# Sublayer turnover reworked: last output tile's x·y term, first normalised tile, weight split placement and row broadcasts

A Trainium2 kernel in raw Bass, reviewed for correctness before it was run.

## The reference

~~~python
import math
import jax, jax.numpy as jnp
from jax import lax
import numpy as np
D_MODEL = 1024
BATCH = 1
SEQ = 128
DEPTH = 2
DEC_BATCH = 1
DEC_SEQ = 256
PAST_LEN = 128
GRID_W = 64
N_EVEN = (DEPTH + 1) // 2
N_ODD = DEPTH // 2
D_A = D_MODEL // 2
D_B = D_MODEL - D_A
A_HEADS = 4
A_DK = D_A // A_HEADS
A_DV = D_A // A_HEADS
B_HEADS = 8
B_DH = D_B // B_HEADS
NA_ROWS = 8
NA_COLS = 16
CHUNK = 32
Q_BLOCK = 128
CONV_W = 3
D_FF = ((8 * D_MODEL // 3 + 127) // 128) * 128
N_MOD = 9
AB_IN = 5 * D_A + 3 * D_B
EPS = 1e-6
LB_MAX = 1.0 - 1e-4
kernel_name = "hybrid_hgrn2_natten_shortconv_diffusion_step"
def rmsnorm(x, g):
    xf = x.astype(jnp.float32)
    y = xf * lax.rsqrt(jnp.mean(xf * xf, axis=-1, keepdims=True) + EPS)
    return (y * g.astype(jnp.float32)).astype(x.dtype)
def adaln(cond, w, b):
    return (jax.nn.silu(cond) @ w + b)[:, None, :]
def mod_chunk(mod, i):
    return mod[..., i * D_MODEL:(i + 1) * D_MODEL]
def pre_norm(x, mod, j, g):
    return rmsnorm(x, g) * (1 + mod_chunk(mod, 3 * j + 1)) + mod_chunk(mod, 3 * j)
def post_residual(x, out, mod, j, g, w):
    return x + w * mod_chunk(mod, 3 * j + 2) * rmsnorm(out, g)
def swiglu(h, w_in, w_out):
    gate, up = jnp.split(h @ w_in, 2, axis=-1)
    return (jax.nn.silu(gate) * up) @ w_out
def hgrn2_lower_bounds(a_lb):
    p = jax.nn.softmax(a_lb.astype(jnp.float32), axis=0)
    return jnp.clip(jnp.cumsum(p, axis=0) - p[0], 0.0, LB_MAX)
def hgrn2_forget(z, lb):
    f = lb + (1.0 - lb) * jax.nn.sigmoid(z)
    log_f = jnp.maximum(jnp.log1p(-lb) + jax.nn.log_sigmoid(z), jnp.log(jnp.maximum(f, 1e-30)))
    k = (1.0 - lb) * jax.nn.sigmoid(-z)
    return log_f, k
def chunk_scan(q, k, v, log_f, s0):
    Bn, L, H, _ = q.shape
    n = L // CHUNK
    def chunks(t):
        return t.reshape(Bn, n, CHUNK, H, t.shape[-1]).transpose(1, 0, 3, 2, 4)
    causal = jnp.tril(jnp.ones((CHUNK, CHUNK), dtype=bool))[:, :, None]
    def step(S, blk):
        qc, kc, vc, gc = blk
        b = jnp.cumsum(gc, axis=2)
        diff = jnp.where(causal, b[:, :, :, None, :] - b[:, :, None, :, :], -jnp.inf)
        decay = jnp.exp(diff)
        att = jnp.einsum('bhtk,bhsk,bhtsk->bhts', qc, kc, decay)
        o = jnp.einsum('bhts,bhsv->bhtv', att, vc) + jnp.einsum('bhtk,bhkv->bhtv', qc * jnp.exp(b), S)
        b_end = b[:, :, -1:, :]
        S = (jnp.exp(b_end[:, :, 0, :])[..., None] * S
             + jnp.einsum('bhsk,bhsv->bhkv', kc * jnp.exp(b_end - b), vc))
        return S, o
    S, o = lax.scan(step, s0, (chunks(q), chunks(k), chunks(v), chunks(log_f)))
    return o.transpose(1, 0, 3, 2, 4).reshape(Bn, L, H, -1), S
def hgrn2_mixer(a_q, a_ffw, a_fbw, a_i, a_g, lb, gnorm, s0):
    Bn, L, _ = a_q.shape
    def heads(t):
        return t.astype(jnp.float32).reshape(Bn, L, A_HEADS, -1)
    q, v = heads(a_q), heads(a_i)
    logf_f, k_f = hgrn2_forget(heads(a_ffw), lb[0].reshape(A_HEADS, A_DK))
    logf_b, k_b = hgrn2_forget(heads(a_fbw), lb[1].reshape(A_HEADS, A_DK))
    o_f, s_f = chunk_scan(q, k_f, v, logf_f, s0[:, 0])
    def flip(t):
        return jnp.flip(t, axis=1)
    o_b, s_b = chunk_scan(flip(q), flip(k_b), flip(v), flip(logf_b), s0[:, 1])
    o = rmsnorm(o_f + flip(o_b), gnorm).reshape(Bn, L, D_A)
    o = o * jax.nn.silu(a_g.astype(jnp.float32))
    return o.astype(a_q.dtype), jnp.stack([s_f, s_b], axis=1)
def na_heads(t):
    Bn, L, _ = t.shape
    return t.reshape(Bn, L, B_HEADS, B_DH).transpose(0, 2, 1, 3)
def context_attention(q, k, v):
    Bn, H, L, dh = q.shape
    nb = L // Q_BLOCK
    scale = 1.0 / math.sqrt(dh)
    qb = q.reshape(Bn, H, nb, Q_BLOCK, dh).transpose(2, 0, 1, 3, 4)
    def blk(qi):
        s = jnp.einsum('bhqd,bhkd->bhqk', qi, k).astype(jnp.float32) * scale
        p = jax.nn.softmax(s, axis=-1).astype(v.dtype)
        return jnp.einsum('bhqk,bhkd->bhqd', p, v)
    o = lax.map(blk, qb)
    return o.transpose(1, 2, 0, 3, 4).reshape(Bn, H, L, dh)
def neighbourhood_attention(q, k, v, ck, cv, rpb):
    Bn, H, L, dh = q.shape
    rows = L // GRID_W
    wr = min(NA_ROWS, rows)
    scale = 1.0 / math.sqrt(dh)
    r = jnp.arange(rows)
    key_rows = jnp.clip(r - wr // 2, 0, rows - wr)[:, None] + jnp.arange(wr)[None, :]
    col = jnp.arange(GRID_W)
    c0 = jnp.clip(col - NA_COLS // 2, 0, GRID_W - NA_COLS)
    col_ok = (col[None, :] >= c0[:, None]) & (col[None, :] < c0[:, None] + NA_COLS)
    qg = q.reshape(Bn, H, rows, GRID_W, dh)
    kg = k.reshape(Bn, H, rows, GRID_W, dh)[:, :, key_rows]
    vg = v.reshape(Bn, H, rows, GRID_W, dh)[:, :, key_rows]
    s_loc = jnp.einsum('bhrqd,bhrjkd->bhrqjk', qg, kg).astype(jnp.float32) * scale
    r_idx = (key_rows - r[:, None] + NA_ROWS - 1)[:, None, :, None]
    c_idx = jnp.clip(col[None, :] - col[:, None], -(NA_COLS - 1), NA_COLS - 1) + NA_COLS - 1
    bias = rpb.astype(jnp.float32)[:, r_idx, c_idx[None, :, None, :]]
    s_loc = jnp.where(col_ok[:, None, :], s_loc + bias[None], -jnp.inf)
    s_loc = s_loc.reshape(Bn, H, rows, GRID_W, wr * GRID_W)
    s_ctx = jnp.einsum('bhrqd,bhcd->bhrqc', qg, ck).astype(jnp.float32) * scale
    p = jax.nn.softmax(jnp.concatenate([s_loc, s_ctx], axis=-1), axis=-1)
    p_loc = p[..., :wr * GRID_W].reshape(Bn, H, rows, GRID_W, wr, GRID_W).astype(v.dtype)
    p_ctx = p[..., wr * GRID_W:].astype(v.dtype)
    o = (jnp.einsum('bhrqjk,bhrjkd->bhrqd', p_loc, vg)
         + jnp.einsum('bhrqc,bhcd->bhrqd', p_ctx, cv))
    return o.reshape(Bn, H, L, dh)
def split_even(p):
    idx = [D_A, 2 * D_A, 3 * D_A, 4 * D_A, 5 * D_A, 5 * D_A + D_B, 5 * D_A + 2 * D_B]
    return jnp.split(p, idx, axis=-1)
def even_mixer_context(h, w_in, w_out, lb, gnorm):
    Bn, L, _ = h.shape
    a_q, a_ff, a_fb, a_i, a_g, b_q, b_k, b_v = split_even(h @ w_in)
    s0 = jnp.zeros((Bn, 2, A_HEADS, A_DK, A_DV), jnp.float32)
    o_a, s_fin = hgrn2_mixer(a_q, a_ff, a_fb, a_i, a_g, lb, gnorm, s0)
    q, k, v = na_heads(b_q), na_heads(b_k), na_heads(b_v)
    o_b = context_attention(q, k, v).transpose(0, 2, 1, 3).reshape(Bn, L, D_B)
    out = jnp.concatenate([o_a, o_b], axis=-1) @ w_out
    return out, s_fin, k, v
def even_mixer_latent(h, w_in, w_out, lb, gnorm, rpb, s_ctx, k_ctx, v_ctx):
    Bn, L, _ = h.shape
    a_q, a_ff, a_fb, a_i, a_g, b_q, b_k, b_v = split_even(h @ w_in)
    o_a, _ = hgrn2_mixer(a_q, a_ff, a_fb, a_i, a_g, lb, gnorm, s_ctx.astype(jnp.float32))
    o_b = neighbourhood_attention(na_heads(b_q), na_heads(b_k), na_heads(b_v), k_ctx, v_ctx, rpb)
    o_b = o_b.transpose(0, 2, 1, 3).reshape(Bn, L, D_B)
    return jnp.concatenate([o_a, o_b], axis=-1) @ w_out
def conv_mixer(h, w_in, conv_w, w_out):
    L = h.shape[1]
    b_gate, c_gate, xin = jnp.split(h @ w_in, 3, axis=-1)
    u = jnp.pad(c_gate * xin, ((0, 0), (CONV_W // 2, CONV_W // 2), (0, 0)))
    y = sum(conv_w[j] * u[:, j:j + L] for j in range(CONV_W))
    return (b_gate * y) @ w_out
def setup_inputs(seed: int = 0) -> dict:
    key = jax.random.key(seed)
    ks = jax.random.split(key, 24)
    D = D_MODEL
    def nrm(k, shape, s):
        return jax.random.normal(k, shape, jnp.float32) * s
    return {
        'x_prompt': nrm(ks[0], (BATCH, SEQ, D), 1.0),
        'x_sample': nrm(ks[1], (DEC_BATCH, DEC_SEQ, D), 1.0),
        'c': nrm(ks[2], (DEC_BATCH, D), 1.0),
        'state_hgrn': nrm(ks[3], (DEC_BATCH, N_EVEN, 2, A_HEADS, A_DK, A_DV), 0.5),
        'cache_k': nrm(ks[4], (DEC_BATCH, N_EVEN, B_HEADS, PAST_LEN, B_DH), 1.0),
        'cache_v': nrm(ks[5], (DEC_BATCH, N_EVEN, B_HEADS, PAST_LEN, B_DH), 1.0),
        'c_ctx': nrm(ks[6], (D,), 1.0),
        'mod_w': nrm(ks[7], (DEPTH, D, N_MOD * D), D ** -0.5),
        'mod_b': nrm(ks[8], (DEPTH, N_MOD * D), 0.02),
        'norm_pre': 1.0 + nrm(ks[9], (DEPTH, 3, D), 0.02),
        'norm_post': 1.0 + nrm(ks[10], (DEPTH, 3, D), 0.02),
        'ffn_w_in': nrm(ks[11], (DEPTH, 2, D, 2 * D_FF), D ** -0.5),
        'ffn_w_out': nrm(ks[12], (DEPTH, 2, D_FF, D), D_FF ** -0.5),
        'ab_w_in': nrm(ks[13], (N_EVEN, D, AB_IN), D ** -0.5),
        'ab_w_out': nrm(ks[14], (N_EVEN, D_A + D_B, D), (D_A + D_B) ** -0.5),
        'a_lb': nrm(ks[15], (N_EVEN, 2, D_A), 1.0),
        'a_gnorm': 1.0 + nrm(ks[16], (N_EVEN, A_DV), 0.02),
        'b_rpb': nrm(ks[17], (N_EVEN, B_HEADS, 2 * NA_ROWS - 1, 2 * NA_COLS - 1), 0.1),
        'cv_w_in': nrm(ks[18], (N_ODD, D, 3 * D), D ** -0.5),
        'cv_conv': nrm(ks[19], (N_ODD, CONV_W, D), CONV_W ** -0.5),
        'cv_w_out': nrm(ks[20], (N_ODD, D, D), D ** -0.5),
    }
def reference(x_prompt, x_sample, c, state_hgrn, cache_k, cache_v, c_ctx, mod_w, mod_b,
              norm_pre, norm_post, ffn_w_in, ffn_w_out, ab_w_in, ab_w_out, a_lb, a_gnorm,
              b_rpb, cv_w_in, cv_conv, cv_w_out):
    lb_all = hgrn2_lower_bounds(a_lb)
    xp, xs = x_prompt, x_sample
    new_s, new_k, new_v = [], [], []
    for l in range(DEPTH):
        mod_p = adaln(c_ctx[None, :], mod_w[l], mod_b[l])
        mod_s = adaln(c, mod_w[l], mod_b[l])
        xp = post_residual(xp, swiglu(pre_norm(xp, mod_p, 0, norm_pre[l, 0]), ffn_w_in[l, 0], ffn_w_out[l, 0]),
                           mod_p, 0, norm_post[l, 0], 0.5)
        xs = post_residual(xs, swiglu(pre_norm(xs, mod_s, 0, norm_pre[l, 0]), ffn_w_in[l, 0], ffn_w_out[l, 0]),
                           mod_s, 0, norm_post[l, 0], 0.5)
        hp = pre_norm(xp, mod_p, 1, norm_pre[l, 1])
        hs = pre_norm(xs, mod_s, 1, norm_pre[l, 1])
        j = l // 2
        if l % 2 == 0:
            op, s_fin, k_ctx, v_ctx = even_mixer_context(hp, ab_w_in[j], ab_w_out[j], lb_all[j], a_gnorm[j])
            new_s.append(s_fin)
            new_k.append(k_ctx)
            new_v.append(v_ctx)
            os_ = even_mixer_latent(hs, ab_w_in[j], ab_w_out[j], lb_all[j], a_gnorm[j], b_rpb[j],
                                    state_hgrn[:, j], cache_k[:, j], cache_v[:, j])
        else:
            op = conv_mixer(hp, cv_w_in[j], cv_conv[j], cv_w_out[j])
            os_ = conv_mixer(hs, cv_w_in[j], cv_conv[j], cv_w_out[j])
        xp = post_residual(xp, op, mod_p, 1, norm_post[l, 1], 1.0)
        xs = post_residual(xs, os_, mod_s, 1, norm_post[l, 1], 1.0)
        xp = post_residual(xp, swiglu(pre_norm(xp, mod_p, 2, norm_pre[l, 2]), ffn_w_in[l, 1], ffn_w_out[l, 1]),
                           mod_p, 2, norm_post[l, 2], 0.5)
        xs = post_residual(xs, swiglu(pre_norm(xs, mod_s, 2, norm_pre[l, 2]), ffn_w_in[l, 1], ffn_w_out[l, 1]),
                           mod_s, 2, norm_post[l, 2], 0.5)
    state_hgrn_new = jnp.stack(new_s, axis=1)
    cache_k_new = jnp.stack(new_k, axis=1)
    cache_v_new = jnp.stack(new_v, axis=1)
    return (xp, xs, state_hgrn_new, cache_k_new, cache_v_new)
_drawn_inputs = setup_inputs
def setup_inputs(seed=0):
    import zlib
    import numpy as np
    out = dict(_drawn_inputs(seed))
    spreads = {}
    factors = {'norm_post': 2.95, 'a_gnorm': 4.979, 'b_rpb': 5.025}
    for name, (base, spread) in spreads.items():
        noise = np.random.default_rng([zlib.crc32(name.encode()), seed]).standard_normal(out[name].shape)
        drawn = base * np.exp(spread * noise) if base else spread * noise
        out[name] = __import__('jax').numpy.asarray(drawn.astype(out[name].dtype))
    for name, factor in factors.items():
        out[name] = (out[name] * factor).astype(out[name].dtype)
    return out
~~~

## The kernel before

This version passed the check below.

Parts that the change does not touch are left out, as marked.

~~~python
from contextlib import ExitStack
import numpy as np
import concourse.bass as bass
from concourse import mybir
P = 128
D_MODEL, SEQ, DEC_SEQ, DEPTH = 1024, 128, 256, 2
NT = SEQ + DEC_SEQ
GROUPS = ((0, SEQ), (SEQ, NT))
KD = D_MODEL // P
D_FF = 2816
KF = D_FF // P
D_A = D_MODEL // 2
HEADS_A, HEADS_B, DH = 4, 8, 64
AB_IN = 8 * D_A
GRID_W, NA_COLS, NA_ROWS, ROWS = 64, 16, 8, DEC_SEQ // 64
RPB_W, RPB_H = 2 * NA_COLS - 1, 2 * NA_ROWS - 1
TOKS = NT // P
UNITS = HEADS_A * TOKS
EPS = 1e-6
LB_MAX = 1.0 - 1e-4
LEVELS = 7
PADDED = NT + 3
RING = 6
SUM_COLS = 44
NEG = -1e30
# ... lines 26 to 28 left out
ALU = mybir.AluOpType
ACT = mybir.ActivationFunctionType
AX = mybir.AxisListType
PAR_MOD, PAR_PRE, PAR_POST, PAR_CONV, PAR_LB, PAR_GN, PAR_COND = 0, 144, 192, 240, 264, 272, 273
PAR_ROWS = 289
SUBLAYERS = (("ffn", 0), ("even", 0), ("ffn", 1), ("ffn", 2), ("odd", 0), ("ffn", 3))
HALF = (0.5, 1.0, 0.5, 0.5, 1.0, 0.5)
BETWEEN = ("modB", "modD", "modE", "modH", "modJ")
MOD_GROUPS = {"mod0": 2, "modA": 4, "modB": 1, "modC": 1, "modD": 1, "modF": 3, "modE": 1, "modG": 3, "modH": 1,
              "modJ": 1}
SUMMED = {0: "modA", 2: "modF", 3: "modG"}
SUMMED_OUT = (0, 1, 3, 4, 6, 7)
SUMMED_IN = 10
ROWS_OUT = {1: 4, 3: 5, 6: 6, 9: 7}
COLS_OUT = {n + 1: k for n, k in ROWS_OUT.items()}
# ... lines 44 to 54 left out
OPEN_BANK = (7, 6, 4, 7)
MOD_BANK = {6: 6, 7: 5, 8: 6, 12: 6, 16: 6, 17: 6}
IN_SLOTS = {"ffn": 22, "even": 16, "odd": 12}
OUT_SLOTS = {"ffn": 12, "even": 4, "odd": 4}
# ... lines 59 to 114 left out
def trunk(nc, x_prompt, x_sample, c, state_hgrn, cache_k, cache_v, c_ctx, mod_w, mod_b, norm_pre, norm_post,
# ... lines 116 to 120 left out
    with ctx:
        def sb(name, shape, dt=F32):
            return ctx.enter_context(nc.sbuf_tensor(name, shape, dt))
        def sem(name):
            return ctx.enter_context(nc.semaphore(name))
        X = sb("X", [P, KD, NT])
        RAW = sb("RAW", [P, RING, 8, 256])
        WH = sb("WH", [P, 4, 8, P], F32R)
        WL = sb("WL", [P, 4, 8, P], F32R)
        TT = sb("TT", [P, 4, NT])
        SQ = sb("SQ", [P, 2, NT])
        with nc.sbuf_tensor("BELOW_KPL", [P, 512], F32):
            with nc.sbuf_tensor("KPL", [P, 4, P], F32R) as KPL:
                pass
        SUMS = sb("SUMS", [P, 3 * NT])
        ACC, ROOT, RSTD = (SUMS[:, i * NT:(i + 1) * NT] for i in range(3))
        IDENT = sb("IDENT", [P, P])
        ONES = sb("ONES", [P, P])
        LMASK = sb("LMASK", [P, LEVELS, P], I32)
        WINDOW = sb("WINDOW", [P, GRID_W])
        PAR = sb("PAR", [P, NT])
        COND = sb("COND", [P, KD, 32])
        ROWS = sb("ROWS", [P, 256])
        MOD = sb("MOD", [P, 144, 2])
        CA = sb("CA", [P, 6, KD, 2])
        CC = sb("CC", [P, 6, KD, 2])
        LBT = sb("LBT", [P, 4, 8])
        SMALL = sb("SMALL", [P, 3, 4])
        STAT = sb("STAT", [P, 8, TOKS])
        EPSC = sb("EPSC", [P, 16])[:, 0:1]
        with nc.sbuf_tensor("OUTF", [P, KD, NT], F32) as OUTF:
            with nc.sbuf_tensor("PARTS", [P, 1024], F32) as PARTS:
                pass
        HH = sb("HH", [P, KD, NT], F32R)
        HL = sb("HL", [P, KD, NT], F32R)
        MIX_WORDS = 17152
        with nc.sbuf_tensor("AH", [P, KF, NT], F32R) as AH:
            with nc.sbuf_tensor("AL", [P, KF, NT], F32R) as AL:
                pass
        with ExitStack() as over_mix:
            def under(name, *shape):
                return over_mix.enter_context(nc.sbuf_tensor(name, [P, *shape], F32R))
            BQH, BKH = under("BQH", 4, NT), under("BKH", 4, NT)
            under("BELOW_KPH", 4 * NT + 384)
            KPH = under("KPH", 4, P)
            under("BELOW_BQL", 512 + 5 * 4 * NT)
            BQL, BKL = under("BQL", 4, NT), under("BKL", 4, NT)
        MIX = sb("MIX", [P, MIX_WORDS])
        W7 = sb("W7", [P, 2, 2, SUM_COLS])
        PICK = sb("PICK", [P, 33])
# ... lines 171 to 180 left out
        BQ, BK, BV = mix(0, 4, NT), mix(W15, 4, NT), mix(2 * W15, TOKS, 512)
        BIAS = [mix(3 * W15, 6, GRID_W), mix(AT0_BIAS, 6, GRID_W)]
        CV = mix(3 * W15 + 896, HEADS_B, DH)
        KP = SUMS[:, 0:512].rearrange("p (a b) -> p a b", a=4)
        STRIP_W = 5 * RPB_W + GRID_W
        STRIP = [ROWS[:, 0:STRIP_W], TT[:, 3, 0:STRIP_W]]
        SQ_ODD = SUMS[:, 0:2 * NT].rearrange("p (a b) -> p a b", a=2)
        AT0 = 3 * W15 + 1408
        QF, KFW, FF, FB, KBW, V, G = (mix(AT0 + i * W15, 4, NT) for i in range(7))
        VT = mix(AT0 + 5 * W15, TOKS, 512)
        CKR = TT[:, :, :].rearrange("p a b -> p (a b)")[:, 0:512]
        QB = BK
        ATT = mix(2 * W15, UNITS, P)
        ST = mix(3 * W15 + 384, 8, P)
        OUTM = mix(AT0 + 2 * W15, KD, NT)
        KS = G.rearrange("p h n -> p (h n)").rearrange("p (u t) -> p u t", u=UNITS)
        KJ = TT[:, :, :].rearrange("p a b -> p (a b)")
        KTOK = TT[:, :, :].rearrange("p a b -> p (a b)")[:, 0:1024].rearrange("p (h j t) -> p h j t", h=2, j=4)
        KOUT = SQ[:, :, :].rearrange("p a b -> p (a b)")[:, 0:512]
        CB, CG = mix(0, KD, PADDED), mix(KD * PADDED, KD, PADDED)
        U = mix(2 * KD * PADDED, 2, PADDED)
        Y = mix((2 * KD + 2) * PADDED, PADDED)
        OUTC = mix((2 * KD + 3) * PADDED + 1, KD, NT)
        XS = mix(0, TOKS, D_MODEL)
        XSQ = mix(TOKS * D_MODEL, TOKS, D_MODEL)
        PS = TT[:, 0:1, :].rearrange("p a (t n) -> p (a t) n", t=3)
        bank = [ctx.enter_context(nc.psum_tensor(f"bank{i}", [P, 512], F32)) for i in range(8)]
# ... lines 208 to 232 left out
        y_scaled = sem("y_scaled")
        stat_done = sem("stat_done")
        sum_step = sem("sum_step")
        row_bcast = sem("row_bcast")
        root_done = sem("root_done")
        rstd_done = sem("rstd_done")
        h_scaled = sem("h_scaled")
        h_full = sem("h_full")
        h_hi = sem("h_hi")
        h_ready = sem("h_ready")
        silu_done = sem("silu_done")
        gated = sem("gated")
        act_hi = sem("act_hi")
        act_ready = sem("act_ready")
        out_sq = sem("out_sq")
        out_done = sem("out_done")
        out_sqy = sem("out_sqy")
        sq_added = sem("sq_added")
        y_added = sem("y_added")
# ... lines 252 to 294 left out
        AB_ORDER = [10, 11, 12, 13, 14, 15, 2, 3, 4, 5, 0, 1, 6, 7, 8, 9]
        def used(st, n, b):
            return 4 + 2 * (stages[st]["m"] + n) + b + 1
        def split_act(e, st, jj, nk, i=0):
# ... lines 299 to 301 left out
            for b in range(2):
                def half(b=b):
                    if b == 0:
                        e.wait_ge(raw_landed[p], (i + uses + 1) * 16)
                    e.wait_ge(half_used, i * 12 + (2 * m + b + 1))
                    e.activation(WH[:, (2 * m + b) % 4, 0:nk, :], RAW[:, p, 0:nk, b * P:(b + 1) * P],
                                 ACT.Copy).then_inc(half_hi, 1)
                yield_b.append(half)
            return yield_b
        def split_dve(e, st, jj, nk, i=0):
            out = []
            p, _ = ring_at(st, jj)
            m = stages[st]["m"] + jj
            for b in range(2):
                def half(b=b):
                    k = (2 * m + b) % 4
                    e.wait_ge(half_hi, i * 12 + (2 * m + b + 1))
                    e.tensor_tensor(WL[:, k, 0:nk, :], RAW[:, p, 0:nk, b * P:(b + 1) * P],
                                    WH[:, k, 0:nk, :].bitcast(F32), ALU.subtract).then_inc(half_ready, 1)
                out.append(half)
            return out
# ... lines 323 to 337 left out
        def pe_half(e, st, jj, xh, xl, nk, out, first, last, i=0, steps=None):
            H = 2 * stages[st]["m"] + jj
            e.wait_ge(half_ready, i * 12 + (H + 1))
            k = H % 4
            for kk in steps or range(nk):
# ... lines 343 to 345 left out
            if not steps or steps[-1] == nk - 1:
                mm.then_inc(half_used, 1)
        def pe_four(e, st, outs, order, high_ready, ready, tail):
            H = 2 * stages[st]["m"]
            kh = [(H + b) % 4 for b in range(4)]
            high_ready(order[0])
            for b in range(4):
                e.wait_ge(half_ready, H + b + 1)
                e.matmul(outs[b], WH[:, kh[b], order[0], :], HH[:, order[0], :], start=True, stop=False)
                e.matmul(outs[b], WL[:, kh[b], order[0], :], HH[:, order[0], :], start=False, stop=False)
# ... lines 356 to 368 left out
            for b in range(4):
                for kk in order[len(order) - tail:]:
# ... lines 371 to 373 left out
                    mm = e.matmul(outs[b], WL[:, kh[b], kk, :], HH[:, kk, :], start=False, stop=last)
                mm.then_inc(half_used, 1)
            yield
        def cols3(t):
            return t[:, 0:NT]
        def rows_of(n):
# ... lines 380 to 415 left out
        def _(sp):
# ... lines 417 to 419 left out
            def wait_ring(g):
                if g >= RING:
                    kind, count = freed[g - RING]
                    if kind == "split":
                        sp.wait_ge(half_ready, 2 * count)
                    elif kind == "sum":
                        sp.wait_ge(mod_step, 16 * count)
# ... lines 427 to 439 left out
        def _(pool):
            pool.memset(ONES[:], 1.0)
            pool.memset(COND[:], 0.0)
            pool.memset(W7[:], 1.0)
            pool.memset(PICK[:], 0.0).then_inc(pick_set, 1)
            pool.wait_ge(pick_set, 1)
            pool.memset(PICK[:, 1:2], 1.0)
            pool.memset(EPSC[:], EPS).then_inc(const_set, 1)
            def first_splits(st):
                pool.wait_ge(half_ready, 2 * stages[st]["m"])
                for n in range(2):
                    for half in split_dve(pool, st, n, 8):
                        half()
            def half_low(st):
                pool.wait_ge(half_ready, 2 * stages[st]["m"] + 3)
                split_dve(pool, st, 1, 8)[1]()
            first_splits("in0")
            pool.dma_start(LMASK[:], level_masks).then_inc(masks_landed, 16)
            pool.dma_start(WINDOW[:], window_mask).then_inc(masks_landed, 16)
            half_low("in1")
            pool.wait_ge(masks_landed, 16 * 2)
            pool.wait_ge(h_ready, 16)
            pool.dma_start(CKR, cache_k[0, 0].rearrange("h t d -> t h d")).then_inc(ctx_landed, 16)
            pool.dma_start(CV, cache_v[0, 0].rearrange("h t d -> t h d")).then_inc(ctx_landed, 16)
            def bias_load(h):
                for j in range(2):
                    off = h * RPB_H * RPB_W + (5 - j) * RPB_W + NA_COLS - 1 - (GRID_W - 1)
                    pool.dma_start(STRIP[h % 2][64 * j:64 * j + 64], bass.AP(
                        tensor=b_rpb.tensor, offset=b_rpb.offset + off,
                        ap=[[1, GRID_W], [1, STRIP_W]])).then_inc(bias_landed[h % 2], 16)
            pool.wait_ge(kout_turned, 1)
            pool.wait_ge(mod_turned, turned_before(first_group("modC")) + 1)
            bias_load(0)
            bias_load(1)
            for h in range(HEADS_B):
                pool.wait_ge(bias_landed[h % 2], 32 * (h // 2 + 1))
                if h >= 2:
                    pool.wait_ge(s_biased, 4 * (h // 2) - 1 + h % 2)
                a = STRIP[h % 2]
                rows = bass.AP(tensor=a.tensor, offset=a.offset, ap=[a.ap[0], [RPB_W, 6], [1, GRID_W]])
                pool.tensor_tensor(BIAS[h % 2], rows, WINDOW[:].rearrange("p (a b) -> p a b", a=1)
                                   .broadcast_to([P, 6, GRID_W]), ALU.add).then_inc(bias_ready, 1)
                if h < HEADS_B - 2:
                    pool.wait_ge(bias_ready, h + 1)
                    bias_load(h + 2)
            pool.wait_ge(pv_done, 24)
            pool.dma_start(ST, state_hgrn[0, 0].rearrange("w h k v -> k (w h) v")).then_inc(state_landed, 16)
            for s in range(2, 6):
                half_low(f"in{s}")
        @block.scalar
        def _(act):
            act.dma_start(IDENT[:], identity).then_inc(setup_landed, 16)
            rows = [(PAR_MOD, mod_b.rearrange("l (t p) -> (l t) p", p=P)),
                    (PAR_PRE, norm_pre.rearrange("l j (t p) -> (l j t) p", p=P)),
                    (PAR_POST, norm_post.rearrange("l j (t p) -> (l j t) p", p=P)),
                    (PAR_CONV, cv_conv.rearrange("o w (t p) -> (o w t) p", p=P)),
                    (PAR_LB, a_lb.rearrange("o w (t p) -> (o w t) p", p=P)),
                    (PAR_GN, a_gnorm),
# ... lines 498 to 518 left out
            def mod_rows_out(g):
                B = bank[MOD_BANK[g]]
# ... lines 521 to 523 left out
            def mod_cols_out(g):
                B = bank[MOD_BANK[g]]
# ... lines 526 to 556 left out
            def high_parts(s, first_full):
                if s:
                    act.wait_ge(coef_ready, 3 * s + 2)
                for d in range(KD):
                    if s == 0 and d % 2 == 0:
                        if d:
                            open_rows_out(d // 2)
                            open_cols_out(d // 2)
                        act.wait_ge(open_ready, d // 2 + 1)
                    act.wait_ge(h_scaled, 8 * s + d + 1)
                    for g, (t0, t1) in enumerate(GROUPS):
                        a = act.activation(HH[:, d, t0:t1], TT[:, d % 2, t0:t1], ACT.Identity,
                                           bias=MOD[:, 24 * s + d, g:g + 1], scale=CA[:, s, d, g:g + 1])
                    a.then_inc(h_hi, 1)
                    if d >= first_full:
                        act.wait_ge(h_ready, 8 * s + d - 1)
                        for g, (t0, t1) in enumerate(GROUPS):
                            a = act.activation(TT[:, 2 + d % 2, t0:t1], TT[:, d % 2, t0:t1], ACT.Identity,
                                               bias=MOD[:, 24 * s + d, g:g + 1], scale=CA[:, s, d, g:g + 1])
                        a.then_inc(h_full, 1)
                if SUBLAYERS[s][0] == "ffn":
                    act.activation(STAT[:, 7, 0:1], EPSC[:], ACT.Silu)
            def tile_squares(s, st, n, b, d):
                act.wait_ge(half_used, used(st, n, b))
                B = bank[4 + d % 4]
                o2, y2 = (ACC[:], RSTD[:]) if d == 0 else (SQ[:, d % 2, :], TT[:, 2 + d % 2, :])
                if d == 0 and s in SUMMED:
                    act.wait_ge(mod_reduced, summed_before(s) + SUMMED_IN)
                if d >= 3:
                    act.wait_ge(sq_added, 6 * s + d - 2)
                act.activation(o2, cols3(B), ACT.Square).then_inc(out_sq, 1)
                if d == 0:
                    act.wait_ge(coef_ready, 3 * s + 3)
                if s == 5 or d == 7:
                    return
# ... lines 592 to 607 left out
            def turnover(s, OUT, n):
# ... lines 609 to 622 left out
                root(sum_out(bank[0], 0), 0, (stat_done, 2 * s + 1))
                act.wait_ge(xy_done, 8 * s + 8)
                tile_scaled(s, OUT, 7)
                root(STAT[:, 4, :], 5, (sum_step, 5 * (s + 1)))
                high_parts(s + 1, 2)
                mod_rows_out(between(s + 1))
            def ffn(s):
                f, st = SUBLAYERS[s][1], f"in{s}"
                def pair(i, j):
# ... lines 632 to 634 left out
                    for b in range(2):
                        nxt[0][b]()
                        act.wait_ge(half_used, i * 12 + used(st, j, b))
                        act.wait_ge(gated, i * 6 + (base + b + 1))
                        act.activation(TT[:, b, :], cols3(bank[b]), ACT.Silu).then_inc(silu_done, 1)
                    nxt[1][0]()
                    nxt[1][1]()
# ... lines 642 to 663 left out
            def even(s):
                def proj(tau):
# ... lines 666 to 670 left out
                    if part in (3, 7):
                        if tau % 2 == 0:
                            return
                        dst = (VT if part == 3 else BV)[:, :, (q // 2) * 256:(q // 2) * 256 + 256]
                        act.wait_ge(half_used, used(f"in{s}", tau // 2, 1))
                        act.activation(dst[:, 0:2, :], ab_bank(tau - 1)[:].rearrange("p (t n) -> p t n", t=2),
                                       ACT.Copy).then_inc(proj_out, 1)
# ... lines 678 to 681 left out
                    B = ab_bank(tau)
                    if part == 4:
                        act.wait_ge(half_used, used(f"in{s}", tau // 2, tau % 2))
                        act.wait_ge(diag_mm, 3)
                        act.activation(G[:, q, :], cols3(B), ACT.Silu).then_inc(proj_out, 1)
                        halves_ahead[tau % 2]()
                        return
                    halves_ahead[tau % 2]()
                    act.wait_ge(half_used, used(f"in{s}", tau // 2, tau % 2))
                    if part == 5:
                        act.activation(BQH[:, q, 0:SEQ], B[:, 0:SEQ], ACT.Copy)
# ... lines 693 to 800 left out
                for h in range(1, HEADS_A + 1):
                    if h < HEADS_A:
                        head_root(h)
                    if h >= 1:
                        act.wait_ge(o_step, 3 * h)
                        act.activation(HH[:, h - 1, :], FF[:, h - 1, :], ACT.Copy).then_inc(cat_hi, 1)
                act.wait_ge(state_stored, 32)
                for n in range(3):
# ... lines 809 to 812 left out
            def odd(s):
                for tau in range(24):
# ... lines 815 to 818 left out
                    if tau < 16:
                        act.wait_ge(half_used, used(f"in{s}", tau // 2, tau % 2))
                        dst = (CB if tau < 8 else CG)[:, d, :]
                        for g, (t0, t1) in enumerate(GROUPS):
# ... lines 823 to 826 left out
                for d in range(KD):
                    act.wait_ge(conv_done, d + 1)
                    if d == 0:
                        act.wait_ge(half_used, used(f"in{s}", 11, 1))
                    for g, (t0, t1) in enumerate(GROUPS):
                        a = act.activation(HH[:, d, t0:t1], CG[:, d, t0 + 1 + g:t1 + 1 + g], ACT.Copy)
# ... lines 833 to 838 left out
            for t in range(TOKS):
                act.wait_ge(x_landed, 16 * TOKS)
                act.activation(XSQ[:, t, :], XS[:, t, :], ACT.Square,
                               accum_out=STAT[:, 4, t:t + 1]).then_inc(x_summed, 1)
            root(STAT[:, 4, :], 5, (x_summed, TOKS))
            open_rows_out(0)
# ... lines 845 to 854 left out
        def _(dve):
# ... lines 856 to 870 left out
            dve.wait_ge(lb_step, 6)
            dve.tensor_scalar(LBT[:, 3, :], LBT[:, 2, :], -1.0, 1.0, ALU.mult, ALU.add).then_inc(lb_step, 1)
            dve.wait_ge(cond_ready, 1)
            for d in range(KD):
                dve.wait_ge(tp_done, 2 + d)
                dve.tensor_copy(X[:, d, :], cols3(bank[1 + d % 4])).then_inc(x_set, 1)
            def coefficients(g):
                m = MOD[:, 8 * g:8 * g + 8, :]
                dve.wait_ge(mod_cols, g + 1)
                dve.tensor_tensor(m, m, PAR[:, 8 * g:8 * g + 8].rearrange("p (t g) -> p t g", g=1)
                                  .broadcast_to([P, 8, 2]), ALU.add).then_inc(coef_step, 1)
                dve.wait_ge(coef_step, g + 1)
                b, part = divmod(g, 3)
# ... lines 884 to 890 left out
                else:
                    c_ = dve.scalar_tensor_tensor(CC[:, b], m, HALF[b], gain, ALU.mult, ALU.mult)
                c_.then_inc(coef_ready, 1)
            def mod_sums(s, q, steps):
                st, n0 = SUMMED[s], summed_before(s) + q
# ... lines 896 to 910 left out
            def one_over(at, n):
                dve.wait_ge(root_done, n)
                dve.reciprocal(STAT[:, at + 1, :], STAT[:, at, :]).then_inc(rstd_done, 1)
            def scaled(s, d):
                if d >= 2:
                    dve.wait_ge(h_hi, 8 * s + d - 1)
                    dve.wait_ge(h_full, 8 * s + d - 1)
                dve.tensor_tensor(TT[:, d % 2, :], X[:, d, :], cols3(bank[5]), ALU.mult).then_inc(h_scaled, 1)
            def full(s, d):
                dve.wait_ge(h_scaled, 8 * s + d + 1)
                if d >= 2:
                    dve.wait_ge(h_ready, 8 * s + d - 1)
                for g, (t0, t1) in enumerate(GROUPS):
                    x = dve.tensor_scalar(TT[:, 2 + d % 2, t0:t1], TT[:, d % 2, t0:t1], CA[:, s, d, g:g + 1],
                                          MOD[:, 24 * s + d, g:g + 1], ALU.mult, ALU.add)
                x.then_inc(h_full, 1)
            def low(s, d):
                dve.wait_ge(h_full, 8 * s + d + 1)
                dve.wait_ge(h_hi, 8 * s + d + 1)
                dve.tensor_tensor(HL[:, d, :], TT[:, 2 + d % 2, :], HH[:, d, :].bitcast(F32),
                                  ALU.subtract).then_inc(h_ready, 1)
            def add_terms(s, d, OUT):
                if d == 0 and s == 5:
                    return
                if d == 0:
                    if s in SUMMED:
                        dve.wait_ge(mod_reduced, summed_before(s) + SUMMED_IN)
                    dve.wait_ge(out_done, 4 + 8 * s + 1)
                    dve.tensor_tensor(ROOT[:], X[:, 0, :], OUT[:, 0, :], ALU.mult).then_inc(xy_done, 1)
                    dve.wait_ge(coef_ready, 3 * s + 3)
                    last = CC[:, s, 7, :].rearrange("p (g n) -> p g n", n=1).broadcast_to([P, 2, SUM_COLS])
                    dve.tensor_tensor(W7[:, :, 1, :], last, last, ALU.mult)
                    return
                dve.wait_ge(out_sq, 8 * s + d + 1)
                dve.wait_ge(sq_added, 6 * s + d - 1)
                dve.tensor_tensor(ACC[:], ACC[:], SQ[:, d % 2, :], ALU.add).then_inc(sq_added, 1)
                if s == 5:
                    return
                dve.wait_ge(out_sqy, 7 * s + d + 1)
                dve.wait_ge(y_added, 6 * s + d - 1)
                dve.tensor_tensor(RSTD[:], RSTD[:], TT[:, 2 + d % 2, :], ALU.add).then_inc(y_added, 1)
                dve.wait_ge(out_done, 4 + 8 * s + d + 1)
                dve.wait_ge(xy_added, 6 * s + d - 1)
                dve.tensor_tensor(TT[:, 0, :], X[:, d, :], OUT[:, d, :], ALU.mult).then_inc(xy_done, 1)
                dve.wait_ge(xy_done, 8 * s + d + 1)
                dve.tensor_tensor(ROOT[:], ROOT[:], TT[:, 0, :], ALU.add).then_inc(xy_added, 1)
            def scale_y(s, OUT, d):
                dve.wait_ge(row_bcast, 2 * s + 2)
                dve.wait_ge(out_done, 4 + 8 * s + d + 1)
                dve.tensor_tensor(OUT[:, d, :], OUT[:, d, :], cols3(bank[4]), ALU.mult).then_inc(y_scaled, 1)
            def add_y(OUT, d, n):
                dve.wait_ge(y_scaled, n)
                dve.tensor_tensor(X[:, d, :], X[:, d, :], OUT[:, d, :], ALU.add).then_inc(x_new, 1)
            def turnover(s, OUT, n):
                add_terms(s, 6, OUT)
                if s < 5:
                    split_dve(dve, f"in{s + 1}", 1, 8)[0]()
                if s < 5:
                    dve.wait_ge(out_sq, 8 * s + 8)
                    dve.tensor_tensor(TT[:, 1, :], X[:, 7, :], cols3(bank[7]), ALU.mult).then_inc(xy_done, 1)
                one_over(0, 2 * s + 2)
                if s == 5:
                    dve.wait_ge(rstd_done, 2 * s + 2)
                    for at in range(2 * TOKS):
                        dve.wait_ge(x_copied, at + 1)
                        dve.wait_ge(out_rows, at + 1)
                        dve.scalar_tensor_tensor(rows_of(at), bank[4 + at % 3][:], STAT[:, 1, at % TOKS:at % TOKS + 1],
                                                 rows_of(at), ALU.mult, ALU.add).then_inc(y_ready, 1)
                    return
                sum_y2, sum_xy = sum_out(bank[0], 1), sum_out(bank[1], 0)
                r, a, q = STAT[:, 1, :], STAT[:, 2, :], STAT[:, 3, :]
                dve.wait_ge(rstd_done, 2 * s + 2)
                dve.wait_ge(stat_done, 2 * s + 2)
                dve.tensor_tensor(a, sum_y2, r, ALU.mult).then_inc(sum_step, 1)
                dve.wait_ge(sum_step, 5 * s + 1)
                dve.scalar_tensor_tensor(a, sum_xy, 2.0, a, ALU.mult, ALU.add).then_inc(sum_step, 1)
                dve.wait_ge(sum_step, 5 * s + 2)
                dve.tensor_tensor(q, a, r, ALU.mult).then_inc(sum_step, 1)
                dve.wait_ge(sum_step, 5 * s + 3)
                dve.tensor_tensor(q, q, STAT[:, 4, :], ALU.add).then_inc(sum_step, 1)
                dve.wait_ge(sum_step, 5 * s + 4)
                dve.tensor_scalar(STAT[:, 4, :], q, 0.0, None, ALU.max).then_inc(sum_step, 1)
                scale_y(s, OUT, 0)
                one_over(5, 2 * s + 3)
                add_y(OUT, 0, 8 * s + 1)
                s += 1
                if s - 1 in SUMMED:
                    dve.wait_ge(mod_reduced, summed_before(s))
                dve.wait_ge(row_bcast, 2 * s + 1)
                dve.wait_ge(x_new, 8 * (s - 1) + 1)
                scaled(s, 0)
                dve.wait_ge(coef_ready, 3 * s + 2)
                full(s, 0)
                for d in range(1, KD):
                    scale_y(s - 1, OUT, d)
                    add_y(OUT, d, 8 * (s - 1) + d + 1)
                    dve.wait_ge(x_new, 8 * (s - 1) + d + 1)
                    scaled(s, d)
                    low(s, d - 1)
                    if d == 1:
                        full(s, d)
                low(s, KD - 1)
                dve.wait_ge(half_ready, 2 * stages[f"in{s}"]["m"] + 4)
            def ffn(s):
                f, st = SUBLAYERS[s][1], f"in{s}"
                def pair(i, j):
                    nxt = [split_dve(dve, st, j + 2 + q, 8, i) for q in range(2)] if j < 20 else \
                        [split_dve(dve, f"out{s}", q, 8) for q in range(2)]
# ... lines 1019 to 1024 left out
                    for b in range(2):
                        nxt[1][b]()
                        mods(2 + 2 * b, 3 + 2 * b)
                        dve.wait_ge(silu_done, i * 6 + (2 + base + b + 1))
                        dve.wait_ge(half_used, i * 12 + used(st, j + 1, b))
                        dve.wait_ge(act_ready, i * 6 + (base + b + 1))
                        dve.tensor_tensor(TT[:, 2 + b, :], TT[:, b, :], cols3(bank[2 + b]),
# ... lines 1032 to 1053 left out
            def even(s):
# ... lines 1055 to 1061 left out
                def proj_low(tau):
                    part, q = divmod(AB_ORDER[tau // 2] * 2 + tau % 2, 4)
                    B = bank[tau % 4]
# ... lines 1065 to 1098 left out
                for step in range(24 + 1):
                    u = step
                    if u < 24:
# ... lines 1102 to 1104 left out
                        if i:
                            S, x0 = score_bank(u)[:, 0:DEC_SEQ], (2 - 2 * (i - 1)) * GRID_W
                            dve.wait_ge(bias_ready, h + 1)
                            dve.scalar_tensor_tensor(S, BIAS[h % 2].rearrange("p a b -> p (a b)")
                                                     [:, x0:x0 + DEC_SEQ], DH ** 0.5, S, ALU.mult,
                                                     ALU.add).then_inc(s_biased, 1)
                            dve.wait_ge(s_biased, 4 * (u // 6) + u % 6 - 1)
                        dve.tensor_reduce(top, score_bank(u)[:, 0:NT if i else P], AX.X,
                                          ALU.max, negate=True).then_inc(s_max, 1)
                        dve.wait_ge(s_max, 2 * u + 1)
                        dve.tensor_scalar(top, top, DH ** -0.5, None, ALU.mult).then_inc(s_max, 1)
# ... lines 1116 to 1185 left out
                for h in range(HEADS_A):
                    dve.wait_ge(st_mm, h + 1)
                    B = bank[(4, 7)[h % 2]]
# ... lines 1189 to 1296 left out
            for d in range(KD):
# ... lines 1298 to 1303 left out
                low(0, d)
            dve.wait_ge(half_ready, 4)
            for s in range(6):
                {"ffn": ffn, "even": even, "odd": odd}[SUBLAYERS[s][0]](s)
        @block.tensor
        def _(pe):
# ... lines 1310 to 1347 left out
            def open_turn(n):
                pick = IDENT[:].rearrange("p (q r) -> p q r", r=32)[:, :, 0:2]
                pe.wait_ge(open_rows, n + 1)
                pe.matmul(bank[OPEN_BANK[n]][:, 0:8].rearrange("p (q g) -> p q g", g=2),
                          ROWS[:, n % 2 * P:n % 2 * P + P], pick, start=True, stop=True).then_inc(open_turned, 1)
            def mod_turn(g):
                pick = IDENT[:].rearrange("p (q r) -> p q r", r=32)[:, :, 0:2]
                B = bank[MOD_BANK[g]]
# ... lines 1356 to 1381 left out
            def sum_turn(s, k):
# ... lines 1383 to 1385 left out
                pe.matmul(sum_bank(k)[:, 256:264].rearrange("p (q j) -> p q j", j=2), ROWS[:, 0:P], pick,
                          start=True, stop=True).then_inc(sum_turned, 1)
            def sums(B, src, weights, columns, opens=False, closes=False):
                for t in range(TOKS):
                    mm = pe.matmul(B[:, columns(t)], src[:, t * P:(t + 1) * P], weights(t),
                                   start=opens and t == 0, stop=closes and t == TOKS - 1)
                return mm
            def spread(B, at):
                for t in range(TOKS):
                    mm = pe.matmul(B[:, t * P:(t + 1) * P], STAT[:, at, t:t + 1].broadcast_to([P, P]), IDENT[:],
                                   start=True, stop=True)
                mm.then_inc(row_bcast, 1)
            def first_four(s):
                steps = pe_four(pe, f"in{s}", [cols3(bank[b]) for b in range(4)], range(KD),
                                lambda kk: pe.wait_ge(h_hi, 8 * s + kk + 1),
                                lambda kk: pe.wait_ge(h_ready, 8 * s + kk + 1), 1)
                if s == 0:
                    open_piece(1)
                next(steps)
                if s == 0:
                    open_turn(1)
                if s:
                    mod_pair(BETWEEN[s - 1], 2, range(2 if SUBLAYERS[s - 1][0] == "ffn" else 5, KD))
                for kk, _ in enumerate(steps, 1):
# ... lines 1410 to 1419 left out
            def last_turnover(s):
# ... lines 1421 to 1426 left out
                sums(bank[0], ACC, ones, at, opens=True)
                pe.wait_ge(out_sq, 8 * s + 8)
                sums(bank[0], SQ[:, 1, :], ones, at, closes=True).then_inc(stat_done, 1)
                pe.wait_ge(out_done, 4 + 8 * s + 7)
                for n in range(TOKS):
# ... lines 1432 to 1439 left out
            def turnover(s):
# ... lines 1441 to 1446 left out
                    mod_pair(BETWEEN[s], 0, range(early))
                one = lambda t: ONES[:, 0:SUM_COLS]
                group = lambda t: min(t, 1)
                def sum_at(t, k):
                    return slice((2 * t + k) * SUM_COLS, (2 * t + k + 1) * SUM_COLS)
                pe.wait_ge(sq_added, 6 * s + 6)
                sums(bank[0], ACC, one, lambda t: sum_at(t, 0), opens=True)
                pe.wait_ge(y_added, 6 * s + 6)
                sums(bank[0], RSTD, one, lambda t: sum_at(t, 1))
                pe.wait_ge(xy_added, 6 * s + 6)
                sums(bank[1], ROOT, one, lambda t: sum_at(t, 0), opens=True)
                pe.wait_ge(out_sq, 8 * s + 8)
                sums(bank[0], SQ[:, 1, :], lambda t: W7[:, group(t), :, :].rearrange("p k n -> p (k n)"),
                     lambda t: slice(2 * t * SUM_COLS, 2 * (t + 1) * SUM_COLS), closes=True).then_inc(stat_done, 1)
                pe.wait_ge(xy_done, 8 * s + 8)
                sums(bank[1], TT[:, 1, :], lambda t: CC[:, s, 7, group(t):group(t) + 1].broadcast_to([P, SUM_COLS]),
                     lambda t: sum_at(t, 0), closes=True).then_inc(stat_done, 1)
                pe.wait_ge(rstd_done, 2 * s + 2)
                spread(bank[4], 1)
                st = BETWEEN[s]
                pe.wait_ge(out_done, 4 + 8 * s + 7)
                mod_pair(st, 0, range(early, early + 3))
                pe.wait_ge(rstd_done, 2 * s + 3)
                spread(bank[5], 6)
                mod_pair(st, 0, range(early + 3, KD))
                mod_pair(st, 2, range(early + 2))
# ... lines 1473 to 1531 left out
            def even(s):
                def proj(tau, steps=None):
# ... lines 1534 to 1551 left out
                    H = 2 * (stages[f"in{s}"]["m"] + j)
                    k = H % 4
                    pe.wait_ge(half_ready, H + 2)
                    for t in ((0, 1), (2,))[tau % 2]:
                        out = ab_bank(tau)[:, (t % 2) * 256:(t % 2) * 256 + 256].rearrange("p (b n) -> p b n", b=2)
# ... lines 1557 to 1562 left out
                    if tau % 2:
                        mm.then_inc(half_used, 2)
                first_four(s)
                mod_turn(between(s))
# ... lines 1567 to 1752 left out
_INS = ['x_prompt', 'x_sample', 'c', 'state_hgrn', 'cache_k', 'cache_v', 'c_ctx', 'mod_w', 'mod_b', 'norm_pre',
        'norm_post', 'ffn_w_in', 'ffn_w_out', 'ab_w_in', 'ab_w_out', 'a_lb', 'a_gnorm', 'b_rpb', 'cv_w_in',
        'cv_conv', 'cv_w_out']
_OUTS = [(1, 128, 1024), (1, 256, 1024), (1, 1, 2, 4, 128, 128), (1, 1, 8, 128, 64), (1, 1, 8, 128, 64)]
def kernel(**inputs):
# ... lines 1758 to 1763 left out
    for name, a in given.items():
        arrays[f"in_{name}"] = a
        args.append(nc.dram_tensor(f"in_{name}", a.shape, mybir.dt.from_np(a.dtype), kind="ExternalInput").ap())
    for i, shape in enumerate(_OUTS):
        args.append(nc.dram_tensor(f"out_{i}", shape, F32, kind="ExternalOutput").ap())
# ... lines 1769 to 1772 left out
~~~

## The change

The change shortens the critical path between two sublayers. VectorE folds the coefficient and X into the last output tile as soon as its matmuls end and adds the product to ROOT, so TensorE needs one sum pass in bank 1 instead of two. The first high part of the next sublayer is shared between ScalarE (prompt columns) and VectorE (sample columns), with a new semaphore `h_part`. GpSimd takes both low halves of the second weight tile, and the row broadcasts become PE transposes.

~~~diff
--- before.py
+++ after.py
@@ -238,8 +238,9 @@
         rstd_done = sem("rstd_done")
         h_scaled = sem("h_scaled")
         h_full = sem("h_full")
         h_hi = sem("h_hi")
+        h_part = sem("h_part")
         h_ready = sem("h_ready")
         silu_done = sem("silu_done")
         gated = sem("gated")
         act_hi = sem("act_hi")
@@ -449,15 +450,16 @@
                 pool.wait_ge(half_ready, 2 * stages[st]["m"])
                 for n in range(2):
                     for half in split_dve(pool, st, n, 8):
                         half()
-            def half_low(st):
-                pool.wait_ge(half_ready, 2 * stages[st]["m"] + 3)
-                split_dve(pool, st, 1, 8)[1]()
+            def second_low(st):
+                pool.wait_ge(half_ready, 2 * stages[st]["m"] + 2)
+                for half in split_dve(pool, st, 1, 8):
+                    half()
             first_splits("in0")
             pool.dma_start(LMASK[:], level_masks).then_inc(masks_landed, 16)
             pool.dma_start(WINDOW[:], window_mask).then_inc(masks_landed, 16)
-            half_low("in1")
+            second_low("in1")
             pool.wait_ge(masks_landed, 16 * 2)
             pool.wait_ge(h_ready, 16)
             pool.dma_start(CKR, cache_k[0, 0].rearrange("h t d -> t h d")).then_inc(ctx_landed, 16)
             pool.dma_start(CV, cache_v[0, 0].rearrange("h t d -> t h d")).then_inc(ctx_landed, 16)
@@ -484,9 +486,9 @@
                     bias_load(h + 2)
             pool.wait_ge(pv_done, 24)
             pool.dma_start(ST, state_hgrn[0, 0].rearrange("w h k v -> k (w h) v")).then_inc(state_landed, 16)
             for s in range(2, 6):
-                half_low(f"in{s}")
+                second_low(f"in{s}")
         @block.scalar
         def _(act):
             act.dma_start(IDENT[:], identity).then_inc(setup_landed, 16)
             rows = [(PAR_MOD, mod_b.rearrange("l (t p) -> (l t) p", p=P)),
@@ -563,9 +565,9 @@
                             open_rows_out(d // 2)
                             open_cols_out(d // 2)
                         act.wait_ge(open_ready, d // 2 + 1)
                     act.wait_ge(h_scaled, 8 * s + d + 1)
-                    for g, (t0, t1) in enumerate(GROUPS):
+                    for g, (t0, t1) in enumerate(GROUPS[:1] if s and d == 0 else GROUPS):
                         a = act.activation(HH[:, d, t0:t1], TT[:, d % 2, t0:t1], ACT.Identity,
                                            bias=MOD[:, 24 * s + d, g:g + 1], scale=CA[:, s, d, g:g + 1])
                     a.then_inc(h_hi, 1)
                     if d >= first_full:
@@ -926,8 +928,10 @@
                 x.then_inc(h_full, 1)
             def low(s, d):
                 dve.wait_ge(h_full, 8 * s + d + 1)
                 dve.wait_ge(h_hi, 8 * s + d + 1)
+                if s and d == 0:
+                    dve.wait_ge(h_part, s)
                 dve.tensor_tensor(HL[:, d, :], TT[:, 2 + d % 2, :], HH[:, d, :].bitcast(F32),
                                   ALU.subtract).then_inc(h_ready, 1)
             def add_terms(s, d, OUT):
                 if d == 0 and s == 5:
@@ -949,9 +953,9 @@
                 dve.wait_ge(out_sqy, 7 * s + d + 1)
                 dve.wait_ge(y_added, 6 * s + d - 1)
                 dve.tensor_tensor(RSTD[:], RSTD[:], TT[:, 2 + d % 2, :], ALU.add).then_inc(y_added, 1)
                 dve.wait_ge(out_done, 4 + 8 * s + d + 1)
-                dve.wait_ge(xy_added, 6 * s + d - 1)
+                dve.wait_ge(xy_added, 7 * s + d - 1)
                 dve.tensor_tensor(TT[:, 0, :], X[:, d, :], OUT[:, d, :], ALU.mult).then_inc(xy_done, 1)
                 dve.wait_ge(xy_done, 8 * s + d + 1)
                 dve.tensor_tensor(ROOT[:], ROOT[:], TT[:, 0, :], ALU.add).then_inc(xy_added, 1)
             def scale_y(s, OUT, d):
@@ -963,12 +967,17 @@
                 dve.tensor_tensor(X[:, d, :], X[:, d, :], OUT[:, d, :], ALU.add).then_inc(x_new, 1)
             def turnover(s, OUT, n):
                 add_terms(s, 6, OUT)
                 if s < 5:
-                    split_dve(dve, f"in{s + 1}", 1, 8)[0]()
-                if s < 5:
-                    dve.wait_ge(out_sq, 8 * s + 8)
-                    dve.tensor_tensor(TT[:, 1, :], X[:, 7, :], cols3(bank[7]), ALU.mult).then_inc(xy_done, 1)
+                    dve.wait_ge(half_used, used(f"out{s}", n, 1))
+                    dve.wait_ge(coef_ready, 3 * s + 3)
+                    for g, (t0, t1) in enumerate(GROUPS):
+                        x = dve.scalar_tensor_tensor(TT[:, 1, t0:t1], bank[7][:, t0:t1], CC[:, s, 7, g:g + 1],
+                                                     X[:, 7, t0:t1], ALU.mult, ALU.mult)
+                    x.then_inc(xy_done, 1)
+                    dve.wait_ge(xy_done, 8 * s + 8)
+                    dve.wait_ge(xy_added, 7 * s + 6)
+                    dve.tensor_tensor(ROOT[:], ROOT[:], TT[:, 1, :], ALU.add).then_inc(xy_added, 1)
                 one_over(0, 2 * s + 2)
                 if s == 5:
                     dve.wait_ge(rstd_done, 2 * s + 2)
                     for at in range(2 * TOKS):
@@ -999,15 +1008,21 @@
                 dve.wait_ge(row_bcast, 2 * s + 1)
                 dve.wait_ge(x_new, 8 * (s - 1) + 1)
                 scaled(s, 0)
                 dve.wait_ge(coef_ready, 3 * s + 2)
+                dve.wait_ge(h_scaled, 8 * s + 1)
+                t0, t1 = GROUPS[1]
+                dve.tensor_scalar(HH[:, 0, t0:t1], TT[:, 0, t0:t1], CA[:, s, 0, 1:2], MOD[:, 24 * s, 1:2],
+                                  ALU.mult, ALU.add).then_inc(h_part, 1)
                 full(s, 0)
+                low(s, 0)
                 for d in range(1, KD):
                     scale_y(s - 1, OUT, d)
                     add_y(OUT, d, 8 * (s - 1) + d + 1)
                     dve.wait_ge(x_new, 8 * (s - 1) + d + 1)
                     scaled(s, d)
-                    low(s, d - 1)
+                    if d > 1:
+                        low(s, d - 1)
                     if d == 1:
                         full(s, d)
                 low(s, KD - 1)
                 dve.wait_ge(half_ready, 2 * stages[f"in{s}"]["m"] + 4)
@@ -1391,14 +1406,17 @@
                                    start=opens and t == 0, stop=closes and t == TOKS - 1)
                 return mm
             def spread(B, at):
                 for t in range(TOKS):
-                    mm = pe.matmul(B[:, t * P:(t + 1) * P], STAT[:, at, t:t + 1].broadcast_to([P, P]), IDENT[:],
-                                   start=True, stop=True)
+                    mm = pe.transpose(B[:, t * P:(t + 1) * P], STAT[:, at, t:t + 1].broadcast_to([P, P]), IDENT[:])
                 mm.then_inc(row_bcast, 1)
+            def high_part(s, kk):
+                pe.wait_ge(h_hi, 8 * s + kk + 1)
+                if s and kk == 0:
+                    pe.wait_ge(h_part, s)
             def first_four(s):
                 steps = pe_four(pe, f"in{s}", [cols3(bank[b]) for b in range(4)], range(KD),
-                                lambda kk: pe.wait_ge(h_hi, 8 * s + kk + 1),
+                                lambda kk: high_part(s, kk),
                                 lambda kk: pe.wait_ge(h_ready, 8 * s + kk + 1), 1)
                 if s == 0:
                     open_piece(1)
                 next(steps)
@@ -1452,16 +1470,13 @@
                 pe.wait_ge(sq_added, 6 * s + 6)
                 sums(bank[0], ACC, one, lambda t: sum_at(t, 0), opens=True)
                 pe.wait_ge(y_added, 6 * s + 6)
                 sums(bank[0], RSTD, one, lambda t: sum_at(t, 1))
-                pe.wait_ge(xy_added, 6 * s + 6)
-                sums(bank[1], ROOT, one, lambda t: sum_at(t, 0), opens=True)
                 pe.wait_ge(out_sq, 8 * s + 8)
                 sums(bank[0], SQ[:, 1, :], lambda t: W7[:, group(t), :, :].rearrange("p k n -> p (k n)"),
                      lambda t: slice(2 * t * SUM_COLS, 2 * (t + 1) * SUM_COLS), closes=True).then_inc(stat_done, 1)
-                pe.wait_ge(xy_done, 8 * s + 8)
-                sums(bank[1], TT[:, 1, :], lambda t: CC[:, s, 7, group(t):group(t) + 1].broadcast_to([P, SUM_COLS]),
-                     lambda t: sum_at(t, 0), closes=True).then_inc(stat_done, 1)
+                pe.wait_ge(xy_added, 7 * s + 7)
+                sums(bank[1], ROOT, one, lambda t: sum_at(t, 0), opens=True, closes=True).then_inc(stat_done, 1)
                 pe.wait_ge(rstd_done, 2 * s + 2)
                 spread(bank[4], 1)
                 st = BETWEEN[s]
                 pe.wait_ge(out_done, 4 + 8 * s + 7)
~~~

## The check

The check is the build for the chip, then a run in the instruction-level simulator with its race detector on. The run must end, and the outputs must be finite and agree with the reference within bounds. The ways it can end:

A. it passes
B. a data race: two accesses to the same memory (SBUF, PSUM or DRAM) that nothing orders, a PSUM bank conflict among them
C. a semaphore race: a wait that different increments can meet, or an increment or clear that is not ordered with a wait and can change what the wait sees
D. deadlock or hang: instructions wait on each other for ever, whether the build finds the cycle, the simulator stops, or the run times out
E. NaN or inf turns up in an output or on the way
F. wrong values: finite, but they differ from the reference by more than the check allows
G. a read of memory that was never written or still holds another tile's data, or an access out of bounds
H. the build refuses the kernel: no space, an operand or instruction that the hardware rules do not allow, or a check of the builder such as low-precision accumulation
I. the chip stops the program with an error

## The review, before the run

**Bank 7 at the turnover (least trust).** Tile 7 ends in `bank[4 + d % 4]`, which is bank 7.

ScalarE squares it in `tile_squares` after `act.wait_ge(half_used, used(st, n, b))` and `sq_added >= 6s+5`. VectorE used to wait `out_sq >= 8s+8`, so its read followed that Square. ScalarE then waited `xy_done >= 8*s+8` before `tile_scaled(s, OUT, 7)` read the bank again.

That second wait protects no bytes: VectorE's instruction writes `TT[:, 1]` and ScalarE's writes OUT. Its visible effect is to keep two engines off bank 7.

The new VectorE code waits only `half_used >= used(f"out{s}", n, 1)` and `coef_ready`, then reads `bank[7][:, t0:t1]` twice. Its preceding `add_terms(s, 6)` reaches only `out_sq >= 8s+7`, which is tile 6. Nothing shown on ScalarE's side makes Square 7 wait for `xy_done` 8s+8. `sq_added` 6s+5 comes from tile 5.

Both engines are therefore released by the same TensorE increment and read the same bank and partitions with no order between them. The Trainium skill's PSUM page says ScalarE-read against VectorE-read on one bank and quadrant collides too. A byte-level detector would ignore two reads; a bank-level one reports them. This occurs at every turnover, s = 0 to 4.

The argument `n` was unused in the visible VectorE `turnover`, and its callers are left out. It should be the last output slot. A smaller value would let VectorE read while TensorE still writes.

**ROOT and the counts.** `xy_added` now gets six increments from d = 1..6 and one in the turnover, seven per sublayer. The waits 7s+d-1, 7s+6 and 7s+7 agree. `xy_done` stays at 1+6+1 = 8. `stat_done` stays at two, bank 0 first. A left-out use of the old `xy_added` count would be stale, but none is visible.

**Bank 1 sums.** `opens=True, closes=True` gives start on t = 0 and stop on t = 2. Later column groups find clear bits and overwrite. The value is still the sum of X·CC·out, because CC is now applied on VectorE.

**HH tile 0.** ScalarE writes columns 0:128 and VectorE 128:384, which are disjoint. VectorE's write follows its own `h_scaled >= 8s+1`. `h_part` rises once per turnover to s. Both readers wait for it: `low` on VectorE, and TensorE through `high_part`. The CA and MOD indices equal those of `full` for g = 1.

HH shares addresses with OUTF. `OUT[:, 0]` is consumed by `add_y`, and `x_new` is waited before `scaled(s, 0)`. TensorE's older HH reads precede `row_bcast`. F32R output from VectorE has precedent in HL.

**Early `low(s, 0)`.** It needs ScalarE's first high part, which needs only `h_scaled` and `coef_ready`. ScalarE has passed both roots by then, so there is no cycle. The turnover still issues low 0 to 7 once each, in order. HL overlays PARTS, but the `mod_reduced` wait still precedes it.

**Weight halves.** `second_low` waits `half_ready >= 2m+2` and supplies 2m+3 and 2m+4. VectorE still waits 2m+4 before its next increments. All of in1 to in5 are covered. WL reuse follows `half_hi`, itself behind `half_used`. No other increment can satisfy these waits early.

**TT[:, 1].** TensorE no longer reads it. VectorE writes it, waits `xy_done` and adds it to ROOT. Its next write, in `scaled` for tile 1 of the next sublayer, follows VectorE's `stat_done >= 2s+2` wait, which is behind TensorE's `xy_added >= 7s+7` wait.

**Transpose in `spread`.** Input, identity and output are fp32 and 128×128. The result is `STAT[j]` in every row, as before, and `then_inc` stays on the last instruction. A step-0 stationary operand was already accepted by the matmul form.

**Numerics.** Only the order, engine or rounding of a few fp32 operations changes. No uninitialised read or shape error was found.

The open question is whether the detector treats the two unordered bank 7 reads as a conflict. The explicit serialisation in the earlier version suggests that it does.

A 34%, B 52%, C 2%, D 3%, E 1%, F 3%, G 1%, H 3%, I 1%.

Forecast: B

## The result

The version failed with a data race.

~~~text
PsumBankConflict: PSUM bank conflict (core 0): DVE READ(bank7) and the earlier Activation READ(bank7) both use PSUM bank 7, partitions 0-31, and nothing orders them: the earlier instruction is Activation instruction #213 and engine DVE is only synchronized with Activation instructions through #211. Two engines may not access one 2048-byte PSUM bank within the same 32-partition quadrant at the same time, reads included and whether or not their bytes overlap (here partitions 0-127 on Activation and 0-127 on DVE): the bank is one single-ported RAM per partition and the hardware does not arbitrate. On trn2 the NEFF runs to completion and NRT reports TRAINIUM_NC_ERROR_TYPE_PSUM_COLLISION (NRT_EXEC_COMPLETED_WITH_ERR, code 1004), a colliding read can return corrupted data and a colliding Activation or DVE write is mostly dropped; measured for every pairing of a PE write, an Activation read or write and a DVE read or write in one block, clean across quadrants and across banks. Order the two with a semaphore wait, or put them on different banks. (neuron-cc's scheduler fences such pairs, in a pass concourse does not run; Tile serializes the accesses to each PSUM bank.)
Prior Instruction I-1113 : ACT Activation wait:S[sq_added]>=5 out=[dt.float32@SQ_set+384:[[768, 128], [1, 384]]] in=[dt.float32@bank7_set:[[512, 128], [1, 384]], 0, 1, 0] func=ActivationFunctionType.Square  update:S[out_sq]++1
Current Instruction I-4151 : DVE TensorScalarPtr wait:S[coef_ready]>=3 out=[dt.float32@TT_set+384:[[1536, 128], [1, 128]]] in=[dt.float32@bank7_set:[[512, 128], [1, 128]], dt.float32@CC_set+14:[[96, 128], [1, 1]], dt.float32@X_set+2688:[[3072, 128], [1, 128]]] op0=AluOpType.mult reverse0=False op1=AluOpType.mult reverse1=False apply_transpose=False is_tensor_scalar_addr=False is_scalar_tensor_tensor=True is_tensor_tensor_scan=False negate_second_output=False 
~~~

## The repair

A later version passed the same check. Against the failing version:

~~~diff
--- before.py
+++ after.py
@@ -962,19 +962,19 @@
                 dve.wait_ge(row_bcast, 2 * s + 2)
                 dve.wait_ge(out_done, 4 + 8 * s + d + 1)
                 dve.tensor_tensor(OUT[:, d, :], OUT[:, d, :], cols3(bank[4]), ALU.mult).then_inc(y_scaled, 1)
             def add_y(OUT, d, n):
                 dve.wait_ge(y_scaled, n)
                 dve.tensor_tensor(X[:, d, :], X[:, d, :], OUT[:, d, :], ALU.add).then_inc(x_new, 1)
             def turnover(s, OUT, n):
                 add_terms(s, 6, OUT)
                 if s < 5:
-                    dve.wait_ge(half_used, used(f"out{s}", n, 1))
+                    dve.wait_ge(out_sq, 8 * s + 8)
                     dve.wait_ge(coef_ready, 3 * s + 3)
                     for g, (t0, t1) in enumerate(GROUPS):
                         x = dve.scalar_tensor_tensor(TT[:, 1, t0:t1], bank[7][:, t0:t1], CC[:, s, 7, g:g + 1],
                                                      X[:, 7, t0:t1], ALU.mult, ALU.mult)
                     x.then_inc(xy_done, 1)
                     dve.wait_ge(xy_done, 8 * s + 8)
                     dve.wait_ge(xy_added, 7 * s + 6)
                     dve.tensor_tensor(ROOT[:], ROOT[:], TT[:, 1, :], ALU.add).then_inc(xy_added, 1)
                 one_over(0, 2 * s + 2)
~~~

## Why

**The fault.** The change removed VectorE's wait for ScalarE's last Square from its `turnover`. Before it, VectorE ran `dve.wait_ge(out_sq, 8 * s + 8)` and then read `cols3(bank[7])`. After it, the read follows `dve.wait_ge(half_used, used(f"out{s}", n, 1))` and `dve.wait_ge(coef_ready, 3 * s + 3)`.

Neither of those waits involves ScalarE's read of the same bank. `half_used` is raised by TensorE's matmuls. `coef_ready` is raised by VectorE itself, in `coefficients`.

**The two accesses.** The last output tile, d = 7, lies in `bank[4 + d % 4]`, which is bank 7. ScalarE's `tile_squares` waits for `half_used` and `sq_added`, then squares the tile into `SQ[:, d % 2, :]`. The message fits s = 0, d = 7:

- `wait:S[sq_added]>=5` is 6·0 + 7 − 2.
- `SQ_set+384` is `SQ[:, 1, :]`.

The VectorE instruction is the first trip of the new loop, g = 0, at s = 0:

- `wait:S[coef_ready]>=3` is 3·0 + 3.
- `CC_set+14` is `CC[:, 0, 7, 0:1]`, since 7·2 + 0 = 14.
- `X_set+2688` is `X[:, 7]`, since 7·384 = 2688, and its output `TT_set+384` is `TT[:, 1]`.

**Why nothing orders them.** The last visible waits of VectorE on ScalarE are in `add_terms(s, 6, OUT)`. They ask for `out_sq >= 8s+7`, `out_sqy >= 7s+7` and `out_done >= 4+8s+7`, which all concern tile 6 or earlier. The tool states the same: VectorE is synchronised with ScalarE "through #211", and the Square is #213.

In the other direction, the Square's `sq_added` wait reaches only an earlier VectorE add. It does not hold the Square behind the new product. TensorE's last `half_used` increment for the tile can therefore release both readers. Both cover partitions 0 to 127, so they share every quadrant of the bank.

**The repair.** One line changes: the `half_used` wait becomes `dve.wait_ge(out_sq, 8 * s + 8)`. Each sublayer's eight Squares raise `out_sq` once each, so at s = 0 the value 8 is reached only when Square 7 completes. VectorE's read is then behind the Square.

Dropping `half_used` loses nothing. The Square itself waits for the tile's last half, so the matmuls are ordered before VectorE through ScalarE. ScalarE's existing `act.wait_ge(xy_done, 8 * s + 8)` keeps `tile_scaled(s, OUT, 7)` behind VectorE's product. Bank 7 goes from matmul to Square, to product, to scaled copy.

This is a cure and does not merely silence the check, because it adds the missing order. It is the order of the earlier passing version.

**What is unrelated.** The repair leaves the folded coefficient, the seven-per-sublayer `xy_added` count, the single bank 1 sum, `h_part`, the early `low(s, 0)`, `second_low` and the transposes as the change wrote them. With them the later version passed.

**Not settled.** The tool message shown names one conflict, at s = 0. The code has the same pattern for s = 1 to 4, but no run shows those. Whether the two reads overlap in time on hardware, and how much time the restored wait costs, was not run.

## On a chip

Harm is likely if the two reads overlap. The Trainium skill's PSUM page reports that a ScalarE read and a VectorE read on one bank and quadrant raise `PSUM_COLLISION` (status 1004), and that colliding readers mostly get wrong data, which here would corrupt the sums behind the normalisation. This rests on that page and the code; no chip run of this kernel is shown.

## The review in hindsight

The review was right. The deciding step was to ask, for each reader of bank 7, what released it: "Both engines are therefore released by the same TensorE increment and read the same bank and partitions with no order between them." It also checked the other direction, noting that `sq_added` 6s+5 comes from an earlier tile. The tool's two instructions are exactly this pair.

There is one real flaw, in confidence. The review left "whether the detector treats the two unordered bank 7 reads as a conflict" open and kept 34% on a pass. It had already cited the rule that two reads collide. It had also seen that ScalarE's `xy_done >= 8*s+8` wait protects no bytes and keeps two engines off bank 7. Together these pointed to bank-level ordering as a requirement that the old code met deliberately.

The checks of `xy_added`, `h_part`, `second_low` and the transposes held: the repair left all of them alone and the later version passed.

## What to carry to other kernels

When a change replaces a wait on another reader of a PSUM bank with a wait on the bank's writer, list every engine that touches that bank and find what orders each pair, reads against reads included. A wait may look unnecessary because no bytes depend on it and still be the only thing keeping two engines off one bank and quadrant. Before letting a reader start earlier, check whether a semaphore still orders it against each other engine that reads or writes the bank, or whether they use different banks.
